# A change to a kernel

A Trainium2 kernel in Tile. Each change is traced through the code before it is run; then its result is given, and at the end why.

## The inputs

From the reference program:

~~~python
D_MODEL = 1024
BATCH = 1
SEQ = 2048
DEPTH = 1
HGRN_KDIM = 128
HGRN_VDIM = 128
HGRN_HEADS = D_MODEL // HGRN_KDIM
HGRN_WIDTH = HGRN_HEADS * HGRN_KDIM
GLA_CHUNK = 64
SG_CHUNK = 128
SG_GROUP_CH = 128
SG_GROUPS = D_MODEL // SG_GROUP_CH
SG_WIDTH = SG_GROUPS * SG_GROUP_CH
IN_SPLITS = (HGRN_WIDTH, HGRN_WIDTH, HGRN_WIDTH, HGRN_WIDTH, HGRN_WIDTH,
             SG_WIDTH, SG_WIDTH, SG_WIDTH, D_MODEL, D_MODEL)
IN_WIDTH = 5 * HGRN_WIDTH + 3 * SG_WIDTH + 2 * D_MODEL
RMS_EPS = 1e-6
LN_EPS = 1e-5
LB_FLOOR = 1e-20
kernel_name = "hgrn2_spatial_gating_hybrid_encoder"
_drawn_inputs = setup_inputs
def setup_inputs(seed: int = 0) -> dict:
    key = jax.random.key(seed)
    ks = jax.random.split(key, 16)
    f32 = jnp.float32
    x = jax.random.normal(ks[0], (BATCH, SEQ, D_MODEL), f32)
    norm_w = 1.0 + 0.05 * jax.random.normal(ks[1], (DEPTH, D_MODEL), f32)
    w_in = jax.random.normal(ks[2], (DEPTH, D_MODEL, IN_WIDTH), f32) * D_MODEL ** -0.5
    lower_bounds = 0.1 * jax.random.normal(ks[3], (DEPTH, 2, HGRN_WIDTH), f32)
    gnorm_w = 1.0 + 0.05 * jax.random.normal(ks[4], (DEPTH, HGRN_VDIM), f32)
    ln_w = 1.0 + 0.05 * jax.random.normal(ks[5], (DEPTH, SG_WIDTH), f32)
    ln_b = 0.02 * jax.random.normal(ks[6], (DEPTH, SG_WIDTH), f32)
    w_s = jax.random.normal(ks[7], (DEPTH, SG_GROUPS, SG_CHUNK, SG_CHUNK), f32) * SG_CHUNK ** -0.5
    b_s = 1.0 + 0.1 * jax.random.normal(ks[8], (DEPTH, SG_GROUPS, SG_CHUNK), f32)
    w_proj_a = jax.random.normal(ks[9], (DEPTH, HGRN_WIDTH, D_MODEL), f32) * HGRN_WIDTH ** -0.5
    w_proj_b = jax.random.normal(ks[10], (DEPTH, SG_WIDTH, D_MODEL), f32) * SG_WIDTH ** -0.5
    w_out = jax.random.normal(ks[11], (DEPTH, D_MODEL, D_MODEL), f32) * D_MODEL ** -0.5
    final_norm_w = 1.0 + 0.05 * jax.random.normal(ks[12], (D_MODEL,), f32)
    return {"x": x, "norm_w": norm_w, "w_in": w_in, "lower_bounds": lower_bounds,
            "gnorm_w": gnorm_w, "ln_w": ln_w, "ln_b": ln_b, "w_s": w_s, "b_s": b_s,
            "w_proj_a": w_proj_a, "w_proj_b": w_proj_b, "w_out": w_out,
            "final_norm_w": final_norm_w}
def setup_inputs(seed=0):
    import zlib
    import numpy as np
    out = dict(_drawn_inputs(seed))
    spreads = {}
    factors = {'gnorm_w': 3.749, 'ln_w': 5.637, 'ln_b': 26.586, 'b_s': 3.136}
    for name, (base, spread) in spreads.items():
        noise = np.random.default_rng([zlib.crc32(name.encode()), seed]).standard_normal(out[name].shape)
        drawn = base * np.exp(spread * noise) if base else spread * noise
        out[name] = __import__('jax').numpy.asarray(drawn.astype(out[name].dtype))
    for name, factor in factors.items():
        out[name] = (out[name] * factor).astype(out[name].dtype)
    return out
~~~

## The kernel

This version passes the check below. Parts that the changes do not touch are left out, as marked.

~~~python
import math
from contextlib import ExitStack
from functools import partial
import concourse.bass as bass
import concourse.tile as tile
from concourse import mybir
from concourse._compat import with_exitstack
from concourse.masks import make_identity, make_lower_triangular, make_upper_triangular
F32 = mybir.dt.float32
F16 = mybir.dt.float16
BF16 = mybir.dt.bfloat16
I32 = mybir.dt.int32
# ... lines 13 to 23 left out
NSEG = 4
SEG = 512
# ... lines 26 to 38 left out
class Trunk:
# ... lines 40 to 46 left out
    def consts(self):
        nc, tc, ctx = self.nc, self.tc, self.ctx
        c = self.c = ctx.enter_context(tc.tile_pool(name="consts", bufs=1))
        self.sm = ctx.enter_context(tc.tile_pool(name="small", bufs=4))
# ... lines 51 to 60 left out
    def scale_x(self):
# ... lines 62 to 64 left out
        with tc.tile_pool(name="ctmp", bufs=1) as ct:
# ... lines 66 to 73 left out
            pb = self.pg.tile([P, 1], F32, name="pb", tag="misc")
            nc.tensor.matmul(pb, self.ones[0:1, :], m1, start=True, stop=True)
            t = ct.tile([P, 1], F32, name="nwm")
            nc.vector.tensor_scalar(out=t, in0=pb, scalar1=1e-30, scalar2=2.0 ** -7, op0=ALU.max, op1=ALU.mult)
# ... lines 78 to 103 left out
    def pow2(self, s, inv, ss, room=0):
# ... lines 105 to 109 left out
        nc.vector.tensor_scalar(out=inv, in0=t, scalar1=2.0 ** (64 - 15 + room), scalar2=None,
                                op0=ALU.mult)
        nc.vector.reciprocal(out=s, in_=inv)
    def plan(self):
# ... lines 114 to 118 left out
        self.todo, self.made, self.hooks = todo, [], []
    def unit(self, w, c0, ahead=2):
        while self.todo and len(self.made) < 1 + ahead and not (self.made and len(self.todo[0]) > 2):
            self.made.append((self.todo[0], self.hook(15 * SEG, self.load(*self.todo.pop(0)))))
        what, got = self.made.pop(0)
        assert what[0] is w and what[1] == c0
        return got() if callable(got) else got
    def step(self, most=2):
        if self.made and callable(self.made[-1][1]):
            self.made[-1] = self.made[-1][0], self.made[-1][1]()
        if self.todo and len(self.made) < most:
            self.made.append((self.todo[0], self.load(*self.todo.pop(0))))
    def load(self, w, c0, width=1):
# ... lines 132 to 135 left out
    def halves(self, w, c0, width):
# ... lines 137 to 139 left out
        for i in range(width):
# ... lines 141 to 144 left out
            junk = wt[:, 1] if wt is not None else got[0][1][:, 0]
# ... lines 146 to 150 left out
            got.append((raw, wt, sb))
            yield
        pb = self.pg.tile([P, 1], F32, name="misc")
        for i, (_, _, sb) in enumerate(got):
            for h in range(2):
                nc.tensor.matmul(pb, self.ones16, sb[:, h:h + 1], start=not (i or h), stop=(i == width - 1 and h == 1))
        s = sm.tile([P, 1], F32, name="ws")
        inv = sm.tile([P, 1], F32, name="winv")
        self.pow2(s, inv, pb)
        us = sm.tile([P, 1], F32, name="wus", bufs=12)
        nc.vector.tensor_tensor(out=us, in0=inv, in1=self.isx, op=ALU.mult)
        out = []
        for raw, wt, _ in got:
            if wt is None:
                wt = self.wu.tile([P, 2, K, N], F16, name="wsplit")
            for h in range(2):
                ks = slice(h * K // 2, (h + 1) * K // 2)
                nc.scalar.activation(out=wt[:, 0, ks], in_=raw[:, ks], func=AF.Copy, scale=s)
# ... lines 169 to 172 left out
            out.append(wt)
# ... lines 174 to 186 left out
    def hook(self, cols, f):
        got = []
        def once():
            if not got:
                got.append(f())
            return got[0]
        self.hooks.append((cols, once))
# ... lines 194 to 212 left out
    def x_tile(self, b, j, nwb, xt):
# ... lines 214 to 219 left out
        for i in range(2):
# ... lines 221 to 226 left out
            nc.scalar.activation(out=dst[:, 0, ks, ts], in_=pt, func=AF.Copy, scale=self.sx)
# ... lines 228 to 239 left out
    def phase1(self):
        nc, tc = self.nc, self.tc
        with ExitStack() as es:
            E = es.enter_context
            R = dict(side="right")
# ... lines 245 to 249 left out
            self.gat = E(tc.tile_pool(name="g_at", bufs=5, **R))
# ... lines 251 to 253 left out
            with tc.tile_pool(name="xp", bufs=3) as self.xp:
                first = [self.x_load(0)]
                self.scale_x()
                with tc.high_priority(40):
                    wi = self.load(*self.todo[0])
                for i in range(2):
                    t = self.gat.tile([P, SEG], F32, name="nwb", tag="at")
                    nc.sync.dma_start(out=t, in_=self.nw[i * SEG:(i + 1) * SEG].partition_broadcast(P))
                    nwb.append(t)
                for b in range(NSEG):
                    for j in range(4):
                        self.x_tile(b, j, nwb, first.pop() if first else self.x_load(4 * b + j))
                        if j == 1 and b == 0:
                            with tc.high_priority(40):
                                self.made.append((self.todo.pop(0), wi()))
                                wi = self.unit(self.w_in, C_I, ahead=0)
                                vt[0] = self.v_seg(0, *wi, range(1))
                        elif j % 2:
# ... lines 272 to 278 left out
            for d in range(2):
# ... lines 280 to 282 left out
                self.wd1.append(w1)
                f1 = c1.tile([P, SEG], F32, name=f"df_{d}")
                nc.gpsimd.memset(f1, 0.0)
                self.df.append(f1)
                m = c1.tile([P, P], F32, name=f"mask_{d}")
                (make_upper_triangular if d == 0 else make_lower_triangular)(nc, m, 1.0, True)
                self.mask.append(m)
            state, last, of, late, outs = None, None, [None] * NSEG, None, None
# ... lines 291 to 295 left out
            def finish(seg, cols=6 * SEG):
                nonlocal last, outs
                h, hh, d, s, ops, v = seg
                if last:
                    last()
# ... lines 301 to 310 left out
                last = states = self.hook(cols, go)
# ... lines 312 to 345 left out
            for t in range(2):
                self.first.append(self.pin.tile([P, SEG], F32, name="pin"))
# ... lines 348 to 352 left out
    def v_seg(self, b, wt, us, js=range(2), v=None):
        v = self.gv.tile([P, 4, U], F32, name="vt") if v is None else v
        for j in js:
            ps = self.pin.tile([P, 2, U], F32, name="pin")
            self.proj_tm(ps, wt, 2 * b + j)
            self.nc.scalar.activation(out=v[:, 2 * j:2 * j + 2, :], in_=ps, func=AF.Copy, scale=us)
        return v
    def q_seg(self, h, hh, s, wt, us):
# ... lines 361 to 364 left out
        nc.scalar.activation(out=sg, in_=ps, func=AF.Sigmoid, scale=us)
# ... lines 366 to 371 left out
    def gla_operands(self, h, hh, d, s, wt, us, q):
# ... lines 373 to 379 left out
        nc.scalar.activation(out=fz[:, 1:SEG + 1], in_=ps, func=AF.Sigmoid, scale=us)
        kk = gt.tile([P, SEG], F32, name="kk")
        nc.scalar.activation(out=kk, in_=ps, func=AF.Sigmoid, scale=nus)
# ... lines 383 to 410 left out
        first, last = (0, 1) if d == 0 else (1, 0)
        kt = gt.tile([P, 2, 6, 64], F32, name="kt")
        kh, wh = (z.rearrange("p (m n b c) -> p m n b c", m=2, b=2, c=64) for z in (kk, w))
        for dst, b in ((kt[:, :, 0:2], first), (kt[:, :, 2 + last::2], last)):
            nc.vector.tensor_tensor(out=dst, in0=kh[:, :, :, b], in1=wh[:, :, :, b], op=ALU.mult)
        fe2 = fe.rearrange("p (n b) -> p n b", b=2)
        nc.vector.tensor_tensor(out=kt[:, :, 2 + first::2], in0=kt[:, :, 0:2],
                                in1=fe2[:, :, last:last + 1].rearrange("p (m n) b -> p m n b", m=2)
# ... lines 419 to 421 left out
        nc.vector.tensor_tensor(out=e8[:, :, last], in0=fe2[:, :, 0], in1=fe2[:, :, 1], op=ALU.mult)
# ... lines 423 to 428 left out
    def gla_scores(self, d, kt, ff, at):
        nc, gt = self.nc, self.gt
        first, last = (0, 1) if d == 0 else (1, 0)
# ... lines 432 to 435 left out
        lr = slice(64 * last, 64 * last + 64)
        q2 = ff.rearrange("p (n t) -> p n t", t=P)
        keys = lambda n, b: kt[:, n // 2].rearrange("p b c -> p (b c)")[:, P * b:P * (b + 1)]
        for what, n in ((1, 0), (2, 0), (1, 1), (2, 1), (1, 2), (2, 2), (1, 3), (0, 0), (2, 3), (0, 2)):
            if what == 0:
                nc.tensor.matmul(s1[:, n:n + 2], keys(n, 0), q2[:, n:n + 2, fr], start=True, stop=True)
            elif what == 1:
# ... lines 443 to 454 left out
        if d == 0:
            at = self.gat.tile([P, 4, P], F32, name="at")
        with self.tc.high_priority(URGENT):
            nc.scalar.activation(out=ks, in_=pk, func=AF.Copy)
        if d == 0:
            first_half(at[fr, :, fr])
            nc.vector.tensor_tensor(out=at[:, :, lr], in0=s2,
                                    in1=m[:, lr].unsqueeze(1).to_broadcast([P, 4, 64]), op=ALU.mult)
        else:
# ... lines 464 to 466 left out
            nc.scalar.activation(out=at[fr, :, lr], in_=s2[fr], func=AF.Copy)
            for z in (fr, lr):
                nc.vector.tensor_tensor(out=at[z, :, z], in0=at[z, :, z], in1=ad[z], op=ALU.add)
        return at, ks
    def gla_states(self, hh, d, ks, e8, v, st):
        nc = self.nc
        last = 1 - d
# ... lines 474 to 479 left out
        for n in order:
            sn = self.gs.tile([P, P], F32, name="st")
            with self.tc.high_priority(URGENT):
                if st is None:
                    nc.vector.tensor_copy(out=sn, in_=pu[:, n, :])
                else:
                    nc.vector.scalar_tensor_tensor(out=sn, in0=st, scalar=e8[:, n, last:last + 1],
                                                   in1=pu[:, n, :], op0=ALU.mult, op1=ALU.add)
            st = sn
            states.append(sn)
        return states
    def gla_outputs(self, hh, d, at, o_st, q0, v, states):
# ... lines 492 to 495 left out
        for n, st in zip(order, states):
            if d:
                nc.tensor.matmul(po[:, n, :], at[:, n, :], v[:, n, hs], start=True, stop=(st is None))
            if st is not None:
                nc.tensor.matmul(po[:, n, :], q0[:, n * P:(n + 1) * P], st, start=(d == 0), stop=True)
        begin = states[0] is None
# ... lines 502 to 542 left out
    def z_sums(self, raw, tmp, s3=True, part=(0, 1)):
        tt = lambda out, x, y, op: self.nc.vector.tensor_tensor(out=out, in0=x, in1=y, op=op)
        a11, a21, a12, a22 = (raw[:, i] for i in range(4))
        if 0 in part:
# ... lines 547 to 549 left out
        if 1 in part:
            tt(tmp[:, 1], a21, a11, ALU.subtract)
            tt(tmp[:, 2], a12, tmp[:, 1], ALU.subtract)
    def xa(self, p, part, i, k):
        if part in (S1, S2, S4):
            return self.xs[p][k // 2][:, i, (S1, S2, S4).index(part), k % 2]
        return self.xT[2 * p + (part in (A22, S3))][:, i, 2 * k + (part in (A12, A22))]
    class Make:
        def __init__(self, tr, src, rt, scale, kind):
            self.tr, self.nc, self.src, self.rt, self.kind = tr, tr.nc, src, rt, kind
            self.s, self.inv = scale or (None, None)
        def load(self):
# ... lines 562 to 564 left out
        def need(self):
            if self.tmp is None:
                self.tmp = self.rt.tile([P, 3, SEG], F32, name="tmp")
        def square(self):
            self.need()
            sm, tr = self.tr.sm, self.tr
            ss = sm.tile([P, 2], F32, name="wss2")
            junk = self.tmp.rearrange("p i n -> p (i n)").bitcast(F16)
            for h in range(2):
                self.nc.scalar.activation(out=junk[:, 1024 * h:1024 * h + 1024], in_=self.raw[:, h],
                                          func=AF.Square, accum_out=ss[:, h:h + 1])
            self.sb = sm.tile([P, 2], BF16, name="wsb2")
            self.nc.gpsimd.tensor_copy(out=self.sb, in_=ss)
        def scale(self):
            self.s, self.inv = self.tr.scale([self.sb[:, i:i + 1] for i in range(2)], ("ws7", "winv7"), 12)
        def sums(self, i):
            self.need()
            if self.kind == "z":
                return self.tr.z_sums(self.raw.rearrange("p h (i t) -> p (h i) t", i=2), self.tmp, part=(i,))
            b11, b12, b21, b22 = self.blocks
            t2, t3, t4 = (self.tmp[:, j] if len(b11.shape) == 2 else
                          self.tmp[:, j].rearrange("p (k n) -> p k n", n=P) for j in range(3))
            sub = lambda out, x, y: self.nc.vector.tensor_tensor(out=out, in0=x, in1=y, op=ALU.subtract)
            if i == 0:
                sub(t3, b22, b12)
                sub(b12, b12, b11)
            else:
                sub(t2, b22, b12)
                sub(t4, b21, t2)
# ... lines 594 to 599 left out
        def split(self, i, pool=None):
            if i == 0:
                self.t = pool[0].tile([P, 2, 7 * SEG], F16, name="seven", tag=pool[1])
            at = (slice(0, 1024), slice(1024, 2048), slice(2048, 2816), slice(2816, 3584))[i]
            src = (self.flat[:, at] if i < 2 else
                   self.tmp.rearrange("p i n -> p (i n)")[:, at.start - 2048:at.stop - 2048])
            self.tr.split([self.t[:, a, at] for a in range(2)], src, self.s)
    def split(self, out, src, s):
        nc = self.nc
        nc.scalar.activation(out=out[0], in_=src, func=AF.Copy, scale=s)
        nc.vector.scalar_tensor_tensor(out=out[1], in0=src, scalar=s, in1=out[0], op0=ALU.mult, op1=ALU.subtract)
    def scale(self, sums, names, bufs):
        nc, sm = self.nc, self.sm
        pb = self.px()[:, 0, 0:1] if self.pq else self.pg.tile([P, 1], F32, name="misc")
        for i, sb in enumerate(sums):
            nc.tensor.matmul(pb, self.ones16, sb, start=(i == 0), stop=(i == len(sums) - 1))
        s = sm.tile([P, 1], F32, name=names[0], bufs=min(bufs, 3))
        inv = sm.tile([P, 1], F32, name=names[1], bufs=bufs)
        self.pow2(s, inv, pb, room=1)
        return s, inv
    def px(self):
        return self.pq.tile([P, 4, P], F32, name="px", bufs=2)
    def make_w(self, w, c0, u, rt, scale=None):
        wide = scale is not None
# ... lines 624 to 631 left out
        return self.Make(self, src, rt, scale, "wide" if wide else "unit")
    @staticmethod
    def wblock(t, i, part, k):
        if part in (T2, T3, T4):
            return t[:, i, 2048:].rearrange("p (j k n) -> p j k n", j=3, k=4)[:, part - T2, k]
        return t[:, i, 0:2048].rearrange("p (h k c n) -> p h k c n", h=2, k=4, c=2)[:, part // 2, k, part % 2]
    def seven(self, side, mm, su, take, lone=False):
# ... lines 639 to 641 left out
        def copy(ps):
            t = self.zs.tile([P, SEG], F32, name="zs")
            self.nc.scalar.activation(out=t, in_=ps, func=AF.Copy, scale=su)
# ... lines 645 to 668 left out
    def mm12(self, ps, lhs, rhs, start):
        nc = self.nc
        for k in range(4):
            for n, (x, y) in enumerate(((0, 0), (0, 1), (1, 0))):
                nc.tensor.matmul(ps, lhs(x, k), rhs(y, k), start=start and not (k or n),
                                 stop=k == 3 and n == 2, skip_group_check=True)
    def side_by_side(self, gens, slots):
        for n in range(7):
            for g in gens:
                next(g)
            for f in slots.get(n, ()):
                f()
    def alone(self, g, slots, whole=False):
        for n in range(8 if whole else 7):
            if n != 2:
                next(g)
            elif self.tail:
                next(self.tail)
                self.tail = None
            for f in slots.get(n, ()):
                f()
        self.tail = None if whole else g
    def value(self, ps, su, more):
        if more is not None:
            self.nc.vector.scalar_tensor_tensor(out=more, in0=ps, scalar=su, in1=more, op0=ALU.mult, op1=ALU.add)
        return more
    def func(self, out, ps, su, more, func):
        if more is None:
            self.nc.scalar.activation(out=out, in_=ps, func=func, scale=su)
# ... lines 698 to 705 left out
    def values(self):
# ... lines 707 to 719 left out
        def norm(t, u, ps):
# ... lines 721 to 724 left out
            nc.scalar.activation(out=v, in_=ps, func=AF.Gelu_apprx_tanh, scale=vus[u] if st.get("late") else wv[u][1])
# ... lines 726 to 752 left out
        right = dict(side="right", reuse_waits="tile")
# ... lines 754 to 758 left out
        self.own = [self.make_w(*x) for x in self.x_units()]
        first, second = self.own[0:2]
        for t in range(early, NT):
# ... lines 762 to 767 left out
            if t == 11:
                first.load()
            elif t == 12:
                first.square()
            elif t == 13:
                first.scale()
                first.sums(0)
                first.sums(1)
            elif t == 14:
                for i in range(4):
                    first.split(i, self.w7)
        second.load()
        second.square()
        second.scale()
        second.sums(0)
        second.sums(1)
# ... lines 784 to 793 left out
    def unit7(self, r):
        m = self.own[r]
        us = self.sm.tile([P, 1], F32, name="us7", bufs=6)
        self.nc.gpsimd.tensor_tensor(out=us, in0=m.inv, in1=self.isx, op=ALU.mult)
        return m.t, us
    def own_slots(self, r):
        a, b = self.own[r + 1], self.own[r + 2]
# ... lines 801 to 803 left out
        return {0: [lambda: half(0)], 1: [lambda: half(1), b.load], 3: [b.square], 4: [b.scale],
                5: [lambda: b.sums(0)], 6: [lambda: b.sums(1)]}
    def branch_b(self):
        nc, tc, sm = self.nc, self.tc, self.sm
        with ExitStack() as es:
# ... lines 809 to 816 left out
            def weigh(at):
                t = vl.tile([P, SEG], F32, name="vl")
                nc.sync.dma_start(out=t, in_=self.w_out[P * (at // 2):P * (at // 2 + 1),
                                                        SEG * (at % 2):SEG * (at % 2 + 1)])
                nc.scalar.activation(out=t, in_=t, func=AF.Square, accum_out=self.wss[:, at:at + 1])
            for u in range(4):
# ... lines 823 to 835 left out
                def values(p):
                    unit = self.unit7(2 * u)
                    def take(i, j, ps, more):
                        v = self.value(ps, unit[1], more)
                        t = self.zs.tile([P, SEG], F32, name="zs") if v is None else v
                        self.func(t, ps, unit[1], v, AF.Gelu_apprx_tanh)
                        yt = y[p, i, j].rearrange("p n t -> p (n t)")
                        nc.vector.tensor_tensor(out=yt, in0=yt, in1=t, op=ALU.mult)
                    return self.x_group(p, p, unit, take)
                def gates(p):
                    unit = self.unit7(2 * u + 1)
                    def take(i, j, ps, more):
                        yt = y[p, i, j].rearrange("p n t -> p (n t)")
                        sg = self.silu7(ps, unit[1], more)
                        nc.vector.tensor_tensor(out=yt, in0=yt, in1=sg, op=ALU.mult)
                        self.keep(0, p, u, i, j, yt, sg)
                    return self.x_group(p, p, unit, take)
                slots = self.own_slots(2 * u)
                todo = list(order)
                if u == 0:
                    slots.setdefault(0, []).append(lambda: self.mixing_bias(0, wsT, bsb))
                    slots.setdefault(6, []).append(lambda: self.mixing_bias(1, wsT, bsb))
                for n in (1, 1, 2, 2, 3, 3, 4, 5):
                    slots.setdefault(n, []).append(lambda: mix(*todo.pop(0)))
                self.side_by_side([values(p) for p in range(2)], slots)
                assert not todo
                slots = self.own_slots(2 * u + 1)
                for n in range(4):
                    slots.setdefault(n + 2, []).append(lambda at=4 * u + n: weigh(at))
                self.side_by_side([gates(p) for p in range(2)], slots)
    def silu7(self, ps, su, more):
        nc = self.nc
        v = self.value(ps, su, more)
        sg = self.zs.tile([P, SEG], F32, name="zs")
        self.func(sg, ps, su, v, AF.Sigmoid)
        if v is None:
            nc.vector.scalar_tensor_tensor(out=sg, in0=ps, scalar=su, in1=sg, op0=ALU.mult, op1=ALU.mult)
        else:
            nc.vector.tensor_tensor(out=sg, in0=v, in1=sg, op=ALU.mult)
        return sg
    def keep(self, kind, p, u, i, j, y, junk):
        nc = self.nc
        nc.sync.dma_start(out=self.y_d[kind][p][u][:, j, i], in_=y)
        at = 4 * u + 2 * j + i
        nc.scalar.activation(out=junk, in_=y, func=AF.Square, accum_out=self.yss[kind][p][:, at:at + 1])
    def z_scale(self, kind, p):
        nc, sm = self.nc, self.sm
        s1 = sm.tile([P, 1], F32, name="zss")
        nc.vector.tensor_reduce(out=s1, in_=self.yss[kind][p], op=ALU.add, axis=AX.X)
        sb = sm.tile([P, 1], BF16, name="zsb")
        nc.gpsimd.tensor_copy(out=sb, in_=s1)
        self.zscale[kind, p] = self.scale([sb], ("zs7", "zinv7"), 8)
    def make_z(self, kind, p, k, rt):
        src = lambda raw: self.nc.sync.dma_start(out=raw, in_=self.y_d[kind][p][k].rearrange("p h i t -> p h (i t)"))
        return self.Make(self, src, rt, self.zscale.get((kind, p)), "z")
    def merge_gates(self):
        nc, tc = self.nc, self.tc
        right = dict(side="right", reuse_waits="tile")
        self.w7b = self.ctx.enter_context(tc.tile_pool(name="w7b", bufs=1, **right)), "w7b"
        with ExitStack() as es:
            left = lambda name, bufs: es.enter_context(tc.tile_pool(name=name, bufs=bufs, reuse_waits="tile"))
            rt2, self.zs = left("rt2", 1), left("zs", 10)
            extra = [("wa", u) for u in range(4)] + [(("zb", p), k) for p in range(2) for k in range(4)] + \
                    [("wo", u) for u in range(4)]
            made = {}
            def out_scale():
                s1 = self.sm.tile([P, 1], F32, name="zss")
                nc.vector.tensor_reduce(out=s1, in_=self.wss, op=ALU.add, axis=AX.X)
                sb = self.sm.tile([P, 1], BF16, name="zsb")
                nc.gpsimd.tensor_copy(out=sb, in_=s1)
                self.out_scale = self.scale([sb], ("wos", "woinv"), 1)
            def begin(e):
                what, u = e
                if what == "wa":
                    m = self.make_w(self.w_proj_a, 0, u, rt2)
                elif what == "wo":
                    m = self.make_w(self.w_out, 0, u, rt2, self.out_scale)
                else:
                    if u == 0:
                        self.z_scale(0, what[1])
# ... lines 916 to 925 stand in the diff
            def end(e, i):
                m = made[e]
                for j in (2 * i, 2 * i + 1):
                    m.split(j, self.w7b)
                if i:
                    d = self.dram.tile([P, 2, 7 * SEG], F16, name=f"kept_{len(self.kept)}")
                    nc.sync.dma_start(out=d, in_=m.t)
                    self.kept[e] = d, m.inv
            begin(extra[0])
            for v in range(8):
                mat, u = v // 4, v % 4
                slots = self.own_slots(8 + v)
                add = lambda n, f: slots.setdefault(n, []).append(f)
                if v == 1:
# ... lines 940 to 945 stand in the diff
                        add((at + 1) % 7, partial(end, what, 0))
                        add((at + 1) % 7, partial(end, what, 1))
                        if e + 1 < len(extra):
                            add((at + 1) % 7, partial(begin, extra[e + 1]))
                def gate(p):
                    unit = self.unit7(8 + v)
                    def take(i, j, ps, more):
                        t = self.value(ps, unit[1], more)
                        g = self.zs.tile([P, SEG], F32, name="zs") if t is None else t
                        self.func(g, ps, unit[1], t, AF.Sigmoid)
                        nc.sync.dma_start(out=self.sg_d[mat][p][u][:, j, i], in_=g)
                    return self.x_group(p, p, unit, take)
                self.side_by_side([gate(p) for p in range(2)], slots)
        self.w7c = self.ctx.enter_context(tc.tile_pool(name="w7c", bufs=1, **right)), "w7c"
    def branch_a(self):
        nc = self.nc
        self.zs = self.ctx.enter_context(self.tc.tile_pool(name="zsz", bufs=10, reuse_waits="tile"))
        self.turns = []
        own, side, self.tail = self.own, 0, None
# ... lines 965 to 971 stand in the diff
            m = pb[i]
            slots = {3: [lambda: m.split(0, pools[i]), lambda: m.split(1)], 4: [lambda: m.split(2), lambda: m.split(3)]}
            if i:
                slots.update({0: [m.scale], 1: [lambda: m.sums(0), lambda: m.sums(1)]})
            if i < 3:
                slots[3].append(pb[i + 1].load)
                slots[6] = [pb[i + 1].square]
            return slots
        unit, z = {}, []
# ... lines 981 to 995 stand in the diff
        return z, lambda: make_pb(3)
    def late_turn(self, most=0):
        while len(self.turns) > most:
            self.turns.pop(0)()
    def ga_group(self, side, p, u, unit):
        nc = self.nc
        def turn(o, sg, i, j):
            pt = self.px()
            for n in range(4):
                nc.tensor.transpose(pt[:, n, :], o[:, n, :], self.ident)
            y = o.rearrange("p n t -> p (n t)")
            nc.vector.scalar_tensor_tensor(out=y, in0=pt.rearrange("p n t -> p (n t)"), scalar=self.gw, in1=sg,
                                           op0=ALU.mult, op1=ALU.mult)
            self.keep(1, p, u, i, j, y, sg)
        def take(i, j, ps, more):
            b, h = 2 * p + i, 2 * u + j
            o = self.zs.tile([P, 4, P], F32, name="zs")
            nc.sync.dma_start(out=o, in_=self.o_d[4 * b:4 * b + 4, h].rearrange("c p v -> p c v"))
            self.turns.append(partial(turn, o, self.silu7(ps, unit[1], more), i, j))
            self.late_turn(2)
        return self.x_group(side, p, unit, take, True)
    def load_z(self, key, k):
        d, _ = self.kept[key, k]
        pool = next(self.z_from)
        t = pool[0].tile([P, 2, 7 * SEG], F16, name="seven", tag=pool[1])
        self.nc.sync.dma_start(out=t, in_=d)
        return t
    def load_w(self, key, u):
        d, inv = self.kept[key, u]
        t = self.w_pools[u][0].tile([P, 2, 7 * SEG], F16, name="seven", tag=self.w_pools[u][1])
        self.nc.sync.dma_start(out=t, in_=d)
        return t, inv
    def unscale(self, inv, winv):
        su = self.sm.tile([P, 1], F32, name="su", bufs=3)
        self.nc.gpsimd.tensor_tensor(out=su, in0=inv, in1=winv, op=ALU.mult)
        return su
    def final(self, z, last):
        nc = self.nc
# ... lines 1034 to 1050 stand in the diff
                        self.z_scale(*zk)
                        for m in mk:
                            m.s, m.inv = self.zscale[zk]
# ... lines 1054 to 1060 stand in the diff
                            if u == 0:
                                add(at, scale)
                            add(at, lambda m=m: m.split(0, next(self.z_from)))
                        else:
                            add(at, lambda m=m, k=k: m.split(k - 1))
                        if k == 2 and u < 3:
                            add(at, mk[u + 1].load)
                if u == 3 and order[n]:
                    early = self.make_z(*order[n], 0, self.rt)
                    add(4, early.load)
                def load(k, v):
                    W[v] = self.load_w(("wa", "wo")[k], v)
                if kind < 2:
                    if W[u] is None:
                        W[u] = self.pb[3].t, self.pb[3].inv
                    if n == 2 and u == 0:
                        add(3, partial(load, 0, 3))
                    if p and u:
                        add(3, partial(load, kind, u - 1))
                    g = self.branch(self.side, kind, p, u, z, W[u])
                else:
                    g = self.output(self.side, p, u, z, W)
                whole = (n, u) in ((3, 3), (5, 3))
                self.alone(g, slots, whole)
                self.side ^= 1
                if (n, u) == (3, 3):
                    self.late_turn()
                    load(1, 3)
                if mk:
                    zn.append(mk[u].t)
            z = zn
    def branch(self, side, kind, p, u, z, w):
        nc = self.nc
        t, winv = w
        su = self.unscale(self.zscale[kind, p][1], winv)
        def load(d, i, j):
            got = self.zs.tile([P, SEG], F32, name="zs")
            nc.sync.dma_start(out=got, in_=d[p][u][:, j, i])
            return got
        def take(i, j, ps, more):
            m = load(self.sg_d[kind], i, j)
            o = load(self.mb_d, i, j) if kind else None
            if more is None:
                nc.vector.scalar_tensor_tensor(out=m, in0=ps, scalar=su, in1=m, op0=ALU.mult, op1=ALU.mult)
            else:
                self.value(ps, su, more)
            self.late_turn()
            self.turns.append(partial(finish, i, j, more, m, o))
        def finish(i, j, more, m, o):
            if more is not None:
                nc.vector.tensor_tensor(out=m, in0=more, in1=m, op=ALU.mult)
            if kind:
                nc.vector.tensor_tensor(out=m, in0=m, in1=o, op=ALU.add)
                self.keep(2, p, u, i, j, m, o)
            else:
                nc.sync.dma_start(out=self.mb_d[p][u][:, j, i], in_=m)
        def mm(ps, n, start):
            x, y = PRODUCTS[n]
            self.mm12(ps, lambda i, k: self.wblock(t, i, y, k), lambda i, k: z[k][:, i, SEG * x:SEG * (x + 1)], start)
        return self.seven(side, mm, su, take, (kind, p, u) != (1, 1, 3))
    def output(self, side, p, t, z, W):
        nc, sm = self.nc, self.sm
        su = self.unscale(self.zscale[2, p][1], W[0][1])
        row = lambda i: slice(SEG * (2 * p + i) + P * t, SEG * (2 * p + i) + P * (t + 1))
        cols = lambda j: slice(SEG * j, SEG * (j + 1))
        xo, sq = {}, sm.tile([P, 4], F32, name="osq", bufs=2)
        def take(i, j, ps, more):
            x = xo[i, j] = self.zs.tile([P, SEG], F32, name="zs")
            nc.sync.dma_start(out=x, in_=self.x[row(i), cols(j)])
            if more is None:
                nc.vector.scalar_tensor_tensor(out=x, in0=ps, scalar=su, in1=x, op0=ALU.mult, op1=ALU.add)
                more = self.zs.tile([P, SEG], F32, name="zs")
            else:
                self.value(ps, su, more)
                nc.vector.tensor_tensor(out=x, in0=x, in1=more, op=ALU.add)
            s = sq[:, 2 * i:2 * i + 2]
            nc.scalar.activation(out=more, in_=x, func=AF.Square, accum_out=s[:, j:j + 1])
            if (i, 1 - j) not in xo:
                return
            nc.gpsimd.tensor_tensor(out=s[:, 0:1], in0=s[:, 0:1], in1=s[:, 1:2], op=ALU.add)
# ... lines 1141 to 1165 left out
    def exact(self):
# ... lines 1167 to 1169 left out
        with ExitStack() as es:
# ... lines 1171 to 1173 left out
            own = self.wu, self.sm
            self.sm = sm = E(tc.tile_pool(name="x_sm", bufs=4))
            self.wu = E(tc.tile_pool(name="x_wu", bufs=3))
            for hp in range(H // 2):
                wi, ui = self.load(self.w_in, C_I + U * hp)()
                for pr in range(NP):
# ... lines 1180 to 1182 left out
                    nc.scalar.activation(out=v, in_=ps, func=AF.Copy, scale=ui)
                    nc.sync.dma_start(out=v_d[2 * pr:2 * pr + 2, :, U * hp:U * (hp + 1)]
                                      .rearrange("c p n -> p c n"), in_=v)
                for d, base in enumerate((C_FF, C_FB, C_Q)):
                    wt, us = self.load(self.w_in, base + U * hp)()
# ... lines 1188 to 1190 left out
                    for hh in range(2):
                        h = 2 * hp + hh
                        for s in range(NSEG):
# ... lines 1194 to 1197 left out
                            nc.scalar.activation(out=a, in_=ps, func=AF.Sigmoid, scale=us)
# ... lines 1199 to 1207 left out
                            nc.scalar.activation(out=k, in_=ps, func=AF.Sigmoid, scale=neg)
# ... lines 1209 to 1211 left out
        self.wu, self.sm = own
        with ExitStack() as es:
# ... lines 1214 to 1217 left out
            for d in range(2):
                nc.vector.memset(S, 0.0)
                with tc.For_i(0, NT, 1) as it:
                    c = it if d == 0 else NT - 1 - it
                    blk = []
                    for i in (0, 1 + 2 * d, 2 + 2 * d):
# ... lines 1224 to 1226 left out
                        blk.append(b)
# ... lines 1228 to 1260 left out
    def run(self):
# ... lines 1262 to 1284 left out
        self.pq = ctx.enter_context(tc.tile_pool(name="p_q", bufs=1, space=PSUM, reuse_waits="tile"))
# ... lines 1286 to 1288 left out
        z, last = self.branch_a()
# ... lines 1290 to 1292 left out
        self.final(z, last)
# ... lines 1294 to 1296 left out
_OUT = (T, D)
def kernel(**inputs):
# ... lines 1299 to 1319 left out
    for name, a in lay:
        a = np.ascontiguousarray(a)
        arrays[f"in_{name}_dram"] = a
        args.append(nc.dram_tensor(f"in_{name}_dram", a.shape, mybir.dt.from_np(a.dtype), kind="ExternalInput").ap())
    args.append(nc.dram_tensor("out_0_dram", _OUT, F32, kind="ExternalOutput").ap())
# ... lines 1325 to 1328 left out
~~~

## The check

Each version is built for the chip and then run in the instruction-level simulator with its race detector on. The run must end, and the outputs must be finite and agree with the reference within bounds. A version can fail by a data race, a semaphore race, a deadlock, NaN or inf, wrong values, a read of memory that it has not written, or a refusal by the build. The simulator fills memory that was never written with NaN and refuses most reads of bytes that still belong to an earlier tile. Tile gives a tile its slot at its first write; tiles of one tag take their slots in the order in which the code first writes them, while other ready work may be reordered; a deadlock over slots is found when the kernel is built. The race detector takes semaphore waits and drains, with what follows from them, as order. Queue order serves between TensorE's matmuls and transposes, except in the row-tile case below; on another engine it does not order a compute instruction's write after an earlier compute instruction's read, whatever the distance. It also counts as data races, when nothing orders them, two engines on one PSUM bank and 32-partition quadrant, reads included; two matmuls from different row tiles of one tiling mode into one bank and quadrant; and two Pool instructions in which different Q7 cores both read or both write the same 16 partitions, the cores being counted from each operand's start partition. A wait on an engine's compute instruction covers its earlier compute instructions. Most reads of SBUF or PSUM bytes last written under another tensor's name are refused, padding included.

## Change 1, to the kernel above

~~~diff
--- before.py
+++ after.py
@@ -916,10 +916,12 @@
                     m = self.make_z(0, what[1], u, rt2)
                 m.load()
                 made[e] = m
+            def square(e):
+                if made[e].inv is None:
+                    made[e].square()
             def weigh(e):
                 m = made[e]
                 if m.inv is None:
-                    m.square()
                     m.scale()
                 m.sums(0)
                 m.sums(1)
@@ -940,6 +942,8 @@
                     add(2, out_scale)
                 for e, what in enumerate(extra):
                     at = 2 + 7 * e // 2
+                    if (at - 1) // 7 == v:
+                        add((at - 1) % 7, partial(square, what))
                     if at // 7 == v:
                         add(at % 7, partial(weigh, what))
                     if (at + 1) // 7 == v:
@@ -965,7 +969,7 @@
         pools = self.w_pools = (self.w7, self.w7, self.w7c, self.w7b)
         pb = self.pb = [self.make_w(self.w_proj_b, 0, u, self.rt) for u in range(4)]
         def pre(m):
-            return {2: [m.load], 4: [m.square], 5: [m.scale], 6: [lambda: m.sums(0), lambda: m.sums(1)]}
+            return {1: [m.load], 4: [m.square], 5: [lambda: m.sums(0), lambda: m.sums(1)], 6: [m.scale]}
         def split(m, pool):
             return {0: [lambda: m.split(0, pool), lambda: m.split(1)], 1: [lambda: m.split(2), lambda: m.split(3)]}
         def make_pb(i):
@@ -981,15 +985,17 @@
         for p in range(2):
             for u in range(4):
                 slots = {}
+                def part(u=u):
+                    z.append(self.load_z(("zb", 0), u))
                 if p == 0:
                     unit[u] = self.unit7(16 + u)
                     if u < 3:
                         slots.update(split(own[17 + u], pools[u + 1]))
                         slots.update(pre(own[18 + u] if u < 2 else pb[0]))
-                elif u == 0:
-                    slots = {3: [lambda: z.extend(self.load_z(("zb", 0), k) for k in range(4))]}
-                else:
+                elif u:
                     slots = make_pb(u - 1)
+                if p:
+                    slots.setdefault(2 + (not u), []).append(part)
                 self.alone(self.ga_group(side, p, u, unit[u]), slots)
                 side ^= 1
         self.side = side
@@ -1034,17 +1040,22 @@
         W = {u: (self.pb[u].t, self.pb[u].inv) if u < 3 else None for u in range(4)}
         order = ((1, 0), (1, 1), (2, 0), (2, 1), None, None)
         zn = early = None
+        over = {}
         for n in range(6):
             kind, p, zk = n // 2, n % 2, order[n - 1] if n else None
             mk, zn = [], []
             if zk:
                 mk = [early] + [self.make_z(*zk, k, self.rt) for k in range(1, 4)]
             for u in range(4):
-                slots = last() if n == 0 and u == 0 else {}
-                add = lambda at, f: slots.setdefault(at, []).append(f)
+                slots, over = dict(over), {}
+                if n == 0 and u == 0:
+                    slots = last()
+                def add(at, f, slots=slots, over=over):
+                    (slots if at < 7 else over).setdefault(at % 7, []).append(f)
                 if n == 0 and u == 0:
                     add(3, self.late_turn)
-                    add(3, lambda: zn.extend(self.load_z(("zb", 1), k) for k in range(4)))
+                if n == 0:
+                    add(2 + (not u), lambda zn=zn, u=u: zn.append(self.load_z(("zb", 1), u)))
                 if mk:
                     m = mk[u]
                     def scale(zk=zk, mk=mk):
@@ -1054,7 +1065,9 @@
                     def begin(m=m):
                         m.sums(0)
                         m.sums(1)
-                    for k, at in enumerate(((2, 4, 5, 6, 6), (2, 2, 3, 4, 5), (2, 2, 3, 4, 5), (1, 1, 2, 3, 4))[u]):
+                    for k, at in enumerate((((2, 4, 5, 6, 6), (2, 2, 3, 4, 5), (2, 2, 3, 4, 5), (1, 1, 2, 3, 4)),
+                                            ((2, 6, 7, 8, 8), (4, 4, 5, 6, 6), (2, 2, 3, 4, 4), (1, 1, 2, 3, 4)))
+                                           [n > 2][u]):
                         if k == 0:
                             add(at, begin)
                         elif k == 1:
~~~

### Trace

1. The diff, in its order.
- Hunk 1 (`merge_gates`): `m.square()` leaves `weigh` and moves into a new `square(e)`. It touches `tmp` of `rt2` and the `small` tags `wss2` and `wsb2`.
- Hunk 2: `square` is queued at position `at - 1`.
- Hunk 3 (`branch_a`, `pre`): `load` moves from key 2 to key 1, `sums` from 6 to 5, `scale` from 5 to 6.
- Hunk 4: the four `load_z(("zb", 0), k)` calls, once all in key 3 of (p=1, u=0), become one `part` per u.
- Hunk 5 (`final`): adds a carry dict `over`, rebinds `add`, and spreads the loads of `("zb", 1)` over u.
- Hunk 6: new slot positions for n > 2, some of 7 and 8.

2. Hunks 1 and 2. `extra` has 4 + 8 + 4 = 16 entries, and `at = 2 + 7 * e // 2` gives 2, 5, 9, 12, 16, ..., 51, 54. Modulo 7 that is always 2 or 5, so `at - 1` is 1 or 4 in the same v.
- Does `made[e]` exist when `square` runs? Entry 0 is begun before the loop. Entry 1 is begun at position 3 and squared at 4. Entry 2 is begun at 6 and squared at 8. Entry 3 is begun at 10 and squared at 11. The last, e=15, is begun at 52 and reached at 53. It exists each time.
- Is `tmp` of `rt2` (bufs=1) still in use? `end(e-1, 1)` reads the old `tmp` at the previous `at + 1`, and the next `square` comes at least one position later in code order. The first write of the new `tmp` therefore follows the last read of the old one in code order.
- Which entries square? "zb" entries receive `self.zscale` and "wo" entries receive `self.out_scale`, so `inv` is set and `square` does nothing for them. For "wa", `inv` is None until `scale`, and `weigh` then calls `scale` after `sb` is written.
- `wsb2` and `wss2` come from `small` with bufs=4. Beside `own_slots` (square in 3, scale in 4), at most two `sb` tiles wait for their `scale`. This closes.

3. Hunk 3, order within one unit. `square` (4) reads `raw` before `sums` (5) alters it with `sub(b12, b12, b11)`. `scale` (6) needs only `self.sb`, written by `square`. The splits, which need `self.s`, come in a later unit. The reordering itself is sound.

4. Hunk 3, the keys. `pre` now returns keys {1, 4, 5, 6}. `split` returns `{0: [lambda: m.split(0, pool), lambda: m.split(1)], 1: [lambda: m.split(2), lambda: m.split(3)]}`, keys {0, 1}. Are the two dictionaries ever merged? They are, in `branch_a` at p == 0, u < 3:
`slots.update(split(own[17 + u], pools[u + 1]))`
`slots.update(pre(own[18 + u] if u < 2 else pb[0]))`
`dict.update` replaces a value under an equal key; it does not join lists. Before the change `pre` held keys {2, 4, 5, 6}, disjoint from {0, 1}. Now key 1 is in both.

5. By hand, p=0, u=0. After the first update: 0 → [split(0), split(1)] of own[17], 1 → [split(2), split(3)] of own[17]. After the second: 0 unchanged, 1 → [own[18].load], 4 → square, 5 → two sums, 6 → scale. `own[17].split(2)` and `own[17].split(3)` are gone. At u=1 the same happens to own[18], and at u=2 to own[19], replaced by `pb[0].load`. `alone` runs only `slots.get(n, ())`, so nothing in it brings the lost calls back.

6. What do the lost calls write? In `Make.split`, `at = (slice(0, 1024), slice(1024, 2048), slice(2048, 2816), slice(2816, 3584))[i]`. Indices 2 and 3 copy `tmp` to columns 2048 to 3583 of both halves of `self.t`, a `[P, 2, 7 * SEG]` F16 tile tagged `pool[1]`. Without them the tile holds only columns 0 to 2047, from `split(0)` and `split(1)`.

7. Are those columns read? At (p=0, u=1), `unit[1] = self.unit7(17)` returns `own[17].t`, and `ga_group` hands it to `x_group`, whose lines are left out. The tile's reader is `wblock`: for `T2, T3, T4` it returns `t[:, i, 2048:]`, rearranged as three blocks of four k. `seven` steps through seven products, and 7 * SEG columns are seven blocks, three of them these. Could something else write them? The only printed writer of `m.t` is `Make.split`. For own[17] it is queued in `branch_a` only through `split(own[17 + u], ...)`; the two calls in `values` and `own_slots` serve other indices: `first` is own[0], and `own_slots(8 + v)` with v up to 7 ends at r = 15, so its `a` is own[16] and its `b` own[17]. `a` is the unit being split there (the lines of `half` are left out), while `b` gets load, square, scale and sums only. So own[17]'s sums exist and its upper columns are never written.

8. What do the bytes hold? own[17] goes to `pools[1]`, which is `self.w7`, the pool that `first.split(i, self.w7)` already filled with a tile of this shape. Its slots have served earlier units, so columns 2048 onward hold an earlier tile's data. The simulator refuses most reads of bytes that still belong to an earlier tile. The later own[18] goes to `self.w7c`, a pool opened at the end of `merge_gates`, and own[19] to `self.w7b`, used for the kept tiles; both lack the same columns, but own[17] is met first. Stale but finite values would be wrong values; the refusal comes before any comparison.

9. Could the build stop earlier? The lost splits remove readers of `tmp`, so its release waits on fewer instructions. `own[18].load` in key 1 writes a new `raw` after the `split(0)` and `split(1)` reads of key 0 in code order. No slot cycle appears from the printed lines; the bufs of `self.rt` are left out.

10. Hunk 4. `part(u=u)` binds u; at p=1 the keys are 3 for u=0 and 2 for the others, through `setdefault`, which joins lists. `make_pb(u - 1)` may hold keys 0, 1, 3, 4 and 6, so nothing is replaced. `z` gets k = 0, 1, 2, 3 in order before `branch` reads `z[k]`. This closes.

11. Hunks 5 and 6. `add` binds the current `slots` and `over` as defaults after `slots = last()`. For n=3, u=0 the positions 2, 6, 7, 8, 8 put `split(0, ...)` at 6, and positions 7 and 8 become keys 0 and 1 of u=1. `zn.append(mk[u].t)` after that unit finds `t` already created at 6. The load of `mk[1]`, at 7, runs in key 0 of u=1, before its `begin` at 4. Rows u > 0 stay below 7. `zn=zn` binds the list of n=0, which becomes `z`. These close.

12. Weighing. One fault is certain on every schedule, since it is in Python's dictionary building: `split(2)` and `split(3)` of own[17], own[18] and own[19] are overwritten by the load under key 1. The first reader is the T-block matmuls of (p=0, u=1) in `branch_a`, taking columns of a `w7` slot that this tile never wrote. The forecast is a refused read of unwritten or earlier-tile bytes.

Verdict before the run: it reads memory that it has not written, or goes out of bounds (chance of passing: 3 in 100).

### Result

The version read memory that it had not written, or went out of bounds.

~~~text
RuntimeError: Attempt to read data for sbuf tensor seven_27415 (id: 3208) accessed memory that's potentially conflicting with
  - seven_26859 (line 602, id: 3163)
~~~

## Trying a fix

Steps 4 to 8 found this. Seven_27415 is likely own[17].t, its upper columns unwritten after the key 1 overwrite; seven_26859 is the earlier tile, and line 602 its tile call in Make.split. Joining the lists supplies the lost splits and keeps the early load.

~~~diff
--- before.py
+++ after.py
@@ -992,5 +992,6 @@
                     if u < 3:
                         slots.update(split(own[17 + u], pools[u + 1]))
-                        slots.update(pre(own[18 + u] if u < 2 else pb[0]))
+                        for at, fs in pre(own[18 + u] if u < 2 else pb[0]).items():
+                            slots.setdefault(at, []).extend(fs)
                 elif u:
                     slots = make_pb(u - 1)
~~~

Key 1 now holds split(2), split(3), then load, so all 3584 columns of own[17] to own[19] are written. The load follows the raw reads of key 0, and the next square at 4 follows the tmp reads of key 1. The other dictionary merges have disjoint keys. The remaining risk is a fault in the spread loads of z, which the first refusal would have hidden, or a slot cycle from the restored splits; the printed order shows none. Chance of passing: 88 in 100.

The patched version passed the check.

The run confirms that joining the lists closes the refusal; the patched version was not run on a chip. The patch cures the fault: the lost splits are queued again, and `load` keeps its early place under key 1, so no part of the change is given up. The left-out lines of `x_group` and the bufs of `self.rt` stay unseen, and which unit the message names stays likely. The hunks were not tested one by one.

## Why change 1 failed

`dict.update` replaces the value under an equal key. Before the change the keys of `pre`, 2, 4, 5 and 6, shared none with the 0 and 1 of `split`, and that alone protected the two upper splits. That most reads of bytes still belonging to an earlier tile are refused comes from the check.

A chip would be harmed too: by the code, nothing writes those columns, so the matmuls would multiply stale F16 values (not run).

The trace in hindsight. The forecast was right. Step 4 decided it, by seeing key 1 in both dictionaries and that `update` replaces; steps 5 to 7 carried it to the unwritten columns. The result settles what step 12 left open, unwritten or earlier-tile bytes: the message names an earlier tile. Steps 7 and 8 rest on left-out lines for `x_group`, `half` and the slots of `self.w7`, so which unit the message names stays likely. The patched version keeps all the other changed lines as they were, which agrees with closing them in steps 2, 3, 10 and 11.

To carry over. When a change moves a step to another key in a schedule built with `dict.update`, check the new key against every dictionary merged into the same slots, because an equal key drops the earlier list and the tile part it would have written.
